# A change to a kernel

A Trainium2 kernel in Tile. Each change is traced through the code before it is run; then its result is given, and at the end why.

## The inputs

From the reference program:

~~~python
D_MODEL = 2048
BATCH = 1
SEQ = 256
DEPTH = 1
CHUNK = 64
NORM_EPS = 1e-6
GDN_HEADS = 8
GDN_HEAD_DIM = 128
GDN_WIDTH = GDN_HEADS * GDN_HEAD_DIM
GDN_CONV = 4
ATT_HEADS = 8
ATT_HEAD_DIM = 128
ATT_WIDTH = ATT_HEADS * ATT_HEAD_DIM
ATT_LEFT_CHUNKS = 8
BAND = (ATT_LEFT_CHUNKS + 1) * CHUNK
REL_MAX = 256
REL_SIZE = REL_MAX + CHUNK
D_FF = 5504
IN_SPLIT = (GDN_WIDTH, GDN_WIDTH, GDN_WIDTH, GDN_WIDTH, GDN_HEADS, GDN_HEADS,
            ATT_WIDTH, ATT_WIDTH, ATT_WIDTH, D_MODEL, D_MODEL)
IN_WIDTH = sum(IN_SPLIT)
kernel_name = "hybrid_gdn_chunkattn_macaron_block"
_drawn_inputs = setup_inputs
def setup_inputs(seed: int = 0) -> dict:
    key = jax.random.key(seed)
    ks = jax.random.split(key, 24)
    f32 = jnp.float32
    L = DEPTH
    nrm = lambda k, shape, fan_in: jax.random.normal(k, shape, f32) * (fan_in ** -0.5)
    gain = lambda k, shape: 1.0 + 0.02 * jax.random.normal(k, shape, f32)
    dt = jnp.exp(jax.random.uniform(ks[8], (L, GDN_HEADS), f32, math.log(1e-3), math.log(1e-1)))
    return {
        "x": jax.random.normal(ks[0], (BATCH, SEQ, D_MODEL), f32),
        "ffn1_norm": gain(ks[1], (L, D_MODEL)),
        "ffn1_w_gate": nrm(ks[2], (L, D_MODEL, D_FF), D_MODEL),
        "ffn1_w_up": nrm(ks[3], (L, D_MODEL, D_FF), D_MODEL),
        "ffn1_w_down": nrm(ks[4], (L, D_FF, D_MODEL), D_FF),
        "mix_norm": gain(ks[5], (L, D_MODEL)),
        "w_in": nrm(ks[6], (L, D_MODEL, IN_WIDTH), D_MODEL),
        "gdn_conv": nrm(ks[7], (L, GDN_CONV, 3 * GDN_WIDTH), GDN_CONV),
        "gdn_A_log": jnp.log(jax.random.uniform(ks[9], (L, GDN_HEADS), f32, 1.0, 16.0)),
        "gdn_dt_bias": dt + jnp.log(-jnp.expm1(-dt)),
        "gdn_out_norm": gain(ks[10], (L, GDN_HEAD_DIM)),
        "att_q_norm": gain(ks[11], (L, ATT_HEAD_DIM)),
        "att_k_norm": gain(ks[12], (L, ATT_HEAD_DIM)),
        "att_rel_bias": 0.1 * jax.random.normal(ks[13], (L, ATT_HEADS, REL_SIZE), f32),
        "w_branch_gdn": nrm(ks[14], (L, GDN_WIDTH, D_MODEL), GDN_WIDTH),
        "w_branch_att": nrm(ks[15], (L, ATT_WIDTH, D_MODEL), ATT_WIDTH),
        "w_out": nrm(ks[16], (L, D_MODEL, D_MODEL), D_MODEL),
        "ffn2_norm": gain(ks[17], (L, D_MODEL)),
        "ffn2_w_gate": nrm(ks[18], (L, D_MODEL, D_FF), D_MODEL),
        "ffn2_w_up": nrm(ks[19], (L, D_MODEL, D_FF), D_MODEL),
        "ffn2_w_down": nrm(ks[20], (L, D_FF, D_MODEL), D_FF),
    }
def setup_inputs(seed=0):
    import zlib
    import numpy as np
    out = dict(_drawn_inputs(seed))
    spreads = {}
    factors = {'ffn1_norm': 5.903,
     'mix_norm': 5.132,
     'gdn_out_norm': 8.0,
     'att_q_norm': 8.0,
     'att_k_norm': 8.0,
     'att_rel_bias': 29.238,
     'ffn2_norm': 22.304}
    for name, (base, spread) in spreads.items():
        noise = np.random.default_rng([zlib.crc32(name.encode()), seed]).standard_normal(out[name].shape)
        drawn = base * np.exp(spread * noise) if base else spread * noise
        out[name] = __import__('jax').numpy.asarray(drawn.astype(out[name].dtype))
    for name, factor in factors.items():
        out[name] = (out[name] * factor).astype(out[name].dtype)
    return out
~~~

## The kernel

This version passes the check below. Parts that the changes do not touch are left out, as marked.

~~~python
from collections import deque
from contextlib import ExitStack
from itertools import chain
import numpy as np
import concourse.bass as bass
import concourse.tile as tile
from concourse import mybir
from concourse._compat import with_exitstack
F32 = mybir.dt.float32
F32R = mybir.dt.float32r
AF = mybir.ActivationFunctionType
ALU = mybir.AluOpType
AX = mybir.AxisListType
P = 128
T = 256
D = 2048
KD = D // P
FF = 5504
KF = FF // P
H = 8
W = H * P
EPS = 1e-6
BIG = 1e30
NB = 22
FAST = (0, 2, 5)
CHUNKS = ((0, 4), (4, 8), (8, 11))
B32 = 32
ZG = (352, 352, 336)
@with_exitstack
def block_kernel(ctx: ExitStack, tc: tile.TileContext, a: dict, out: bass.AP):
    nc = tc.nc
    PS = bass.MemoryType.PSUM
    cp = ctx.enter_context(tc.tile_pool(name="const", bufs=1))
    hp = ctx.enter_context(tc.tile_pool(name="heap", bufs=NB))
    tp = ctx.enter_context(tc.tile_pool(name="tmp", bufs=2))
    sp = ctx.enter_context(tc.tile_pool(name="small", bufs=1))
    dp = ctx.enter_context(tc.tile_pool(name="dram", bufs=1, space=bass.MemoryType.DRAM))
    accp = ctx.enter_context(tc.tile_pool(name="acc", bufs=4, space=PS))
    corep = ctx.enter_context(tc.tile_pool(name="core", bufs=4, space=PS))
    def heap(shape, dt, name):
        return hp.tile(shape, dt, tag="h", name=name)
    def acc_bank(name):
        return accp.tile([P, 512], F32, tag="acc", name=name)
    def core_bank(name):
        return corep.tile([P, 512], F32, tag="core", name=name)
    def f32(ap):
        return ap.bitcast(F32)
    vec = cp.tile([P, a["vec"].shape[1]], F32, name="vec")
    nc.sync.dma_start(vec, a["vec"])
    warm = cp.tile([P, 1], F32, name="warm")
# ... lines 51 to 53 left out
    xd = [[dp.tile([P, 512], F32, name=f"xd{d}{t}") for t in range(2)] for d in range(4)]
    def load_x(k, n):
        nc.sync.dma_start(xT[k // 8][:, k % 8 : k % 8 + n, :], a["x"][:, k : k + n, :])
    cst = cp.tile([P, 6, P], F32, name="cst")
    ident, upper, lower, m_lo, m_up, ones = (cst[:, i, :] for i in range(6))
    hd = cp.tile([P, 2, H], F32, name="hd")
    vcol = lambda i: vec[:, i : i + 1]
    V_N = (0, KD, 2 * KD)
    V_CONV = 3 * KD
    V_QN, V_KN, V_ON = (V_CONV + 96 + i for i in range(3))
    def rsqrt(dst, v, n, nm):
        s = tp.tile([P, 32], F32, name=f"rs_s{nm}", tag="su", bufs=4)[:, :n]
        r = tp.tile([P, 32], F32, name=f"rs_r{nm}", tag="su", bufs=4)[:, :n]
        nc.scalar.activation(s, v, AF.Sqrt)
        nc.vector.reciprocal(r, s)
        nc.vector.tensor_mul(s, r, r)
        nc.vector.tensor_mul(s, s, v)
        nc.vector.tensor_scalar(s, s, -0.5, 1.5, op0=ALU.mult, op1=ALU.add)
        nc.vector.tensor_mul(dst, r, s)
    later = deque()
    def after(n, fn):
        later.append([n, fn])
    def tick():
        for job in later:
            job[0] -= 1
        while later and later[0][0] <= 0:
            later.popleft()[1]()
    def flush():
        while later:
            later.popleft()[1]()
    def split_to(hi, lo, src):
        nc.scalar.copy(hi, src)
        nc.vector.tensor_sub(lo, src, f32(hi))
    def turn(src, n, name):
        for c0 in range(0, n, 2):
            ps = core_bank(f"{name}_{c0}")
            m = min(2, n - c0)
            for c in range(m):
                for t in range(2):
                    nc.tensor.transpose(
                        ps[:, c * T + t * P : c * T + (t + 1) * P], src(t)[:, (c0 + c) * P : (c0 + c + 1) * P], ident
                    )
            yield c0, m, ps[:, : m * T].rearrange("p (c t) -> p c t", c=m)
    class Xr:
        def __init__(self, nm, wi, fast=()):
            self.nm, self.wi, self.fast = nm, wi, fast
            self.blk, self.half = {}, None
            self.acc = sp.tile([P, 2, 4], F32, name=f"ssq{nm}", tag="ssq", bufs=2)
            self.rn = sp.tile([P, 2], F32, name=f"rn{nm}", tag="rn", bufs=2)
        def place(self, j):
            if j in self.fast:
                self.blk[j] = heap([P, 2, 8, P], F32R, f"xf{self.nm}_{j}")
            elif self.half is None:
                self.half = heap([P, 2, 2, 4, P], F32R, f"xr{self.nm}_{j}")
                self.blk[j] = self.half[:, 0]
            else:
                self.blk[j], self.half = self.half[:, 1], None
            return self.blk[j]
        def w(self, j, i):
            return vcol(V_N[self.wi] + 2 * j + i)
        def plain(self, j, src):
            b = self.place(j)
            for i in range(2):
                hi, lo = (b[:, s, 2 * i : 2 * i + 2, :].rearrange("p t x -> p (t x)") for s in range(2))
                nc.scalar.activation(hi, src(i), AF.Copy, scale=self.w(j, i))
                nc.vector.scalar_tensor_tensor(lo, src(i), self.w(j, i), f32(hi), op0=ALU.mult, op1=ALU.subtract)
        def sums(self, a, s):
            nc.vector.tensor_add(s[:, 0], a[:, 1], a[:, 3])
            nc.vector.tensor_sub(s[:, 1], s[:, 0], a[:, 0])
            nc.vector.tensor_sub(s[:, 2], a[:, 0], a[:, 1])
            nc.vector.tensor_sub(s[:, 3], a[:, 2], s[:, 1])
        def scale(self, j, src, a):
            for i in range(2):
                nc.scalar.activation(
                    a[:, 2 * i : 2 * i + 2, :].rearrange("p t x -> p (t x)"), src(i), AF.Copy, scale=self.w(j, i)
                )
        def more(self, j, src, blocks=slice(4, 8)):
            a, s = (wide(f"x{x}{self.nm}{j}").rearrange("p (b x) -> p b x", x=P) for x in "as")
            self.scale(j, src, a)
            self.sums(a, s)
            for b, v in ((0, a), (4, s)):
                if b >= blocks.start:
                    split_to(self.blk[j][:, 0, b : b + 4], self.blk[j][:, 1, b : b + 4], v)
        def add(self, j, src):
            if j in self.fast:
                self.place(j)
                self.more(j, src, slice(0, 8))
            else:
                self.plain(j, src)
        def turn(self, g, xs):
            for c0, m, ps in turn(lambda t: xs[t], 4, f"xt{self.nm}{g}"):
                self.add(2 * g + c0 // 2, lambda i: ps[:, i, :])
        def square(self, g, xs):
            for t in range(2):
                sq = wide(f"sq{self.nm}_{g}{t}")
                nc.scalar.activation(sq, xs[t], AF.Square, accum_out=self.acc[:, t, g : g + 1])
        def finish(self):
            v = sp.tile([P, 2], F32, name=f"nv{self.nm}", tag="nv", bufs=2)
            nc.vector.reduce_sum(v, self.acc, axis=AX.X)
            nc.vector.tensor_scalar(v, v, 1.0 / D, EPS, op0=ALU.mult, op1=ALU.add)
            rsqrt(self.rn, v, 2, f"n{self.nm}")
        def sums_of(self, j, i):
            return [self.blk[j][:, s, i] for s in range(2)]
        def st(self, k, t):
            return self.sums_of(k // 2, 2 * (k % 2) + t)
    def quads(blk):
        return lambda k, t: [blk[k // 4][:, k % 4, s, t * P : (t + 1) * P] for s in range(2)]
    def t_pieces(src, c0, nt, k0, k1):
        for k in range(k0, k1, 2):
            e = min(k + 2, k1)
            yield src[c0 : c0 + nt, :, k * P : e * P].rearrange("c p x -> p c x"), nt, e - k
    def n_pieces(src, n, kt):
        per = 1024 // n
        for k in range(0, kt, per):
            e = min(k + per, kt)
            yield src[:, k * n : e * n], n, e - k
    FG = [(c, min(4, KF - c)) for c in range(0, KF, 4)]
    def fast_pairs(f, i):
        return () if f == "1" and i == 0 else FAST
    def plan():
        for f in "12":
            for a0, a1 in CHUNKS:
                for i in range(a0, a1):
                    c, m = FG[i]
                    for j, gu in enumerate(zip(*(t_pieces(a[w + f], c, m, 0, KD) for w in ("wg", "wu")))):
                        yield j in fast_pairs(f, i), gu
                for d in range(4):
                    yield from twos(t_pieces(a["wd" + f], 4 * d, 4, FG[a0][0], sum(FG[a1 - 1])))
            if f == "2":
                return
            yield from twos(mixing())
    def twos(pieces):
        for p in pieces:
            yield False, (p, next(pieces))
    def mixing():
        c0 = 0
        for n in ZG:
            yield from n_pieces(a["wv"][:, c0 * KD : (c0 + n) * KD], n, KD)
            c0 += n
        for g in range(4):
            yield from n_pieces(a["wa"][g], 512, KD)
        for c in range(0, 24, 4):
            yield from t_pieces(a["wc"], c, 4, 0, KD)
        for d in range(4):
            yield from t_pieces(a["wbr"], KD + 4 * d, 4, 0, H)
        for d in range(4):
            yield from t_pieces(a["wgt"], KD + 4 * d, 4, 0, KD)
        for g in (4, 5):
            yield from n_pieces(a["wa"][g], 512, KD)
        for d in range(4):
            yield from t_pieces(a["wgt"], 4 * d, 4, 0, KD)
        for d in range(4):
            yield from t_pieces(a["wbr"], 4 * d, 4, 0, H)
        for d in range(4):
            yield from t_pieces(a["wo"], 4 * d, 4, 0, KD)
    weights = enumerate(plan())
    loaded, ready = deque(), deque()
    PREP, LOAD = 5, 2
    def load():
        i, (fast, pieces) = next(weights, (None, (None, None)))
        if pieces is None:
            return
        raw = heap([P, 2, 1024], F32, f"raw{i}")
        for at, (src, n, kk) in enumerate(pieces):
            if len(src.shape) == 3:
                nc.sync.dma_start(raw[:, at, : n * kk * P].rearrange("p (c x) -> p c x", c=n), src)
            else:
                nc.sync.dma_start(raw[:, at, : n * kk], src)
        loaded.append((i, fast, pieces, raw))
    def begin():
        while len(loaded) < 1 + LOAD and len(loaded) < left[0]:
            load()
        left[0] -= 1
        i, fast, pieces, raw = loaded.popleft()
        if not fast:
            out = []
            ms = [n * kk * (P if len(src.shape) == 3 else 1) for src, n, kk in pieces]
            cuts = [(slice(0, 2), ms[0])] if ms[0] == ms[1] else [(slice(at, at + 1), m) for at, m in enumerate(ms)]
            hl = [heap([P, 2, 1024], F32R, f"w{x}{i}") for x in "hl"]
            todo = [tuple(w[:, at, :m] for w in (*hl, raw)) for at, m in cuts]
            for hi, _, src in todo:
                nc.scalar.copy(hi, src)
            for at, (src, n, kk) in enumerate(pieces):
                if len(src.shape) == 3:
                    n *= P
                    cols = [w[:, at, : ms[at]].rearrange("p (c k x) -> p c k x", k=kk, x=P) for w in hl]
                    cols = [[w[:, :, j, :] for j in range(kk)] for w in cols]
                else:
                    cols = [[w[:, at, j * n : (j + 1) * n] for j in range(kk)] for w in hl]
                out.append((1, (*cols, n)))
            begun.append((todo, out))
            return
        n = pieces[0][1] * P
        s = heap([P, 4, n], F32, f"s{i}")
        w1 = heap([P, 2, 2 * n], F32R, f"w{i}")
        w2 = heap([P, 2, n], F32R, f"v{i}")
        R = raw[:, :, : 2 * n].rearrange("p b (c k x) -> p b c k x", k=2, x=P)
        S = s.rearrange("p b (c x) -> p b c x", x=P)
        nc.vector.tensor_sub(S[:, 0:2], R[:, 1].rearrange("p c k x -> p k c x"), R[:, :, :, 0])
        nc.vector.tensor_add(S[:, 2], S[:, 1], R[:, 0, :, 0])
        nc.vector.tensor_sub(S[:, 3], R[:, 0, :, 1], S[:, 2])
        col = lambda w: w.rearrange("p (c x) -> p c x", x=P)
        parts = [(w1[:, 0], w1[:, 1], raw[:, 0, : 2 * n]), (col(w2[:, 0]), col(w2[:, 1]), R[:, 1, :, 1])]
        for hi, lo, src in parts:
            nc.scalar.copy(hi, src)
        sh, sl = (heap([P, 4, n], F32R, f"s{x}{i}") for x in "hl")
        nc.scalar.copy(sh, s)
        parts.append((sh, sl, s))
        k = w1.rearrange("p s (c k x) -> p s c k x", k=2, x=P)
        w11, w21 = ([k[:, s, :, b, :] for s in range(2)] for b in range(2))
        t1, t3, t2, t4 = ((sh[:, b], sl[:, b]) for b in range(4))
        w22 = (w2[:, 0], w2[:, 1])
        prods = ((1, 0, w11), (2, 2, w21), (6, 5, t2), (7, 6, t3), (4, 3, t4), (5, 4, t1), (3, 7, w22))
        begun.append((parts, [(4, prods)]))
    begun = deque()
    taken = [0]
    def prepare():
        if not begun or (taken[0] and left[0]):
            begin()
        if len(begun) == 1 and taken[0] and left[0]:
            begin()
        todo, out = begun.popleft()
        for hi, lo, src in todo:
            nc.vector.tensor_sub(lo, src, f32(hi))
        ready.extend(out)
    left = [sum(1 for _ in plan())]
    def take_weights():
        tick()
        while sum(c for c, _ in ready) <= min(PREP, taken[0]) and (left[0] or begun):
            prepare()
        taken[0] += 1
        return ready.popleft()[1]
    def run(gen):
        for _ in gen:
            pass
    def weave(core, fill):
        for n in core:
            for _ in range(n):
                next(fill, None)
    def product(dst, act, wt, start, stop):
        (ah, al), (wh, wl) = act, wt
        dst = dst[:, : int(np.prod(wh.shape[1:]))]
        if len(wh.shape) == 3:
            dst = dst.rearrange("p (c x) -> p c x", x=P)
        nc.tensor.matmul(dst, ah, wh, start=start, stop=False)
        nc.tensor.matmul(dst, ah, wl, start=False, stop=False)
        nc.tensor.matmul(dst, al, wh, start=False, stop=stop)
    def gemm(pss, kt, st, n):
        run(gemm_steps(pss, kt, st, n))
    def gemm_steps(pss, kt, st, n):
        k = 0
        while k < kt:
            wh, wl, m = take_weights()
            assert m == n, (m, n)
            for w in zip(wh, wl):
                for t in range(2):
                    product(pss[t], st(k, t), w, k == 0, k == kt - 1)
                k += 1
            if k < kt:
                yield
    def pair(name):
        return [acc_bank(f"{name}{t}") for t in range(2)]
    def wide(name, n=512):
        return tp.tile([P, 512], F32, name=name, tag="w", bufs=8)[:, :n]
    def gate_up(nm, f, i, xr, jobs, feed):
        c, m = FG[i]
        n, fast = m * P, fast_pairs(f, i)
        size = {b: len(fast) for b in range(1, 9)}
        for b in (2, 3, 4, 8):
            size[b] += 2 * (KD // 2 - len(fast))
        size[8] -= len(fast)
        done = dict.fromkeys(size, 0)
        banks = {}
        def add(b, act, wt):
            if b not in banks:
                banks[b] = (acc_bank if b < 5 else core_bank)(f"pf{nm}_{c}_{b}")[:, :n]
            done[b] += 1
            product(banks[b], act, wt, done[b] == 1, done[b] == size[b])
        ev = {}
        idle = 0
        for j in range(KD // 2):
            if j in fast:
                ps = take_weights()
                for at, (b, i7, w) in enumerate(ps):
                    add(b, xr.sums_of(j, i7), w)
                    if at == 3:
                        tick()
            else:
                for s in range(2):
                    wh, wl, _ = take_weights()
                    if feed and s == 0:
                        feed(j)
                    for k, w in enumerate(zip(wh, wl)):
                        for t in range(2):
                            add((2, 4, 3, 8)[2 * s + t], xr.st(2 * j + k, t), w)
                    idle += 1
                    if idle > 3 and jobs:
                        jobs.popleft()()
            if fast and j == fast[-1]:
                idle = 1
                g0, u0, g1, u1 = (wide(f"e{nm}_{c}_{x}", n) for x in range(4))
                nc.scalar.copy(g0, banks[1])
                nc.vector.tensor_add(u0, banks[6], g0)
                nc.vector.tensor_add(g1, banks[7], u0)
                nc.vector.tensor_add(u1, banks[5], g1)
                nc.vector.tensor_add(u0, banks[5], u0)
                ev = {2: g0, 3: u0, 4: g1, 8: u1}
        if i == 0:
            xr.finish()
        gs = [ev.get(b) if fast else wide(f"g{nm}_{c}{b}", n) for b in (2, 4)]
        us = [ev.get(b) if fast else wide(f"u{nm}_{c}{b}", n) for b in (3, 8)]
        src = dict(banks)
        if fast:
            for b in (2, 3, 4, 8):
                nc.vector.tensor_add(ev[b], banks[b], ev[b])
            src = ev
        for t in range(2):
            sc = xr.rn[:, t : t + 1]
            nc.scalar.activation(gs[t], src[(2, 4)[t]], AF.Silu, scale=sc)
        for t in range(2):
            sc = xr.rn[:, t : t + 1]
            nc.vector.scalar_tensor_tensor(us[t], src[(3, 8)[t]], sc, gs[t], op0=ALU.mult, op1=ALU.mult)
        return us
    def ffn(nm, xr, nxt, feed=None):
        f = "1" if feed else "2"
        jobs = deque()
        def hidden(hb, us, m, c0):
            for c, mm, ps in turn(lambda t: us[t][:, c0 * P :], min(2, m - c0), f"{hb.name}_{c0}"):
                dst = hb[:, c0 : c0 + mm]
                split_to(dst[:, :, 0, :], dst[:, :, 1, :], ps)
        for a0, a1 in CHUNKS:
            hid = []
            for i in range(a0, a1):
                m = FG[i][1]
                us = gate_up(nm, f, i, xr, jobs, feed if i == 0 else None)
                hb = heap([P, 4, 2, T], F32R, f"hid{nm}_{i}")
                hid.append(hb)
                for c0 in range(0, m, 2):
                    jobs.append(lambda hb=hb, us=us, m=m, c0=c0: hidden(hb, us, m, c0))
            n = 3
            while jobs:
                after(n, jobs.popleft())
                n += 1
            last = a1 == len(FG)
            for d in range(4):
                pd = pair(f"pd{nm}_{a0}{d}")
                xs = fetch(d, f"{nm}{a0}")
                gemm(pd, sum(FG[a1 - 1]) - FG[a0][0], quads(hid), 512)
                for t in range(2):
                    nc.vector.scalar_tensor_tensor(xs[t], pd[t], 0.5, xs[t], op0=ALU.mult, op1=ALU.add)
                if not last:
                    put(xs, d)
                elif nxt:
                    norm(nxt, d, xs)
                elif d < 3:
                    after(3, lambda d=d, xs=xs: store(d, xs))
                else:
                    store(d, xs)
    def fetch(d, nm):
        xs = [wide(f"x{nm}_{d}{t}") for t in range(2)]
        for t in range(2):
            nc.sync.dma_start(xs[t], xd[d][t])
        return xs
    def put(xs, d):
        for t in range(2):
            nc.sync.dma_start(xd[d][t], xs[t])
    def norm(nxt, d, xs):
        put(xs, d)
        nxt.square(d, xs)
        after(3, lambda: nxt.turn(d, xs))
    def store(d, xs):
        for c0, m, ps in turn(lambda t: xs[t], 4, f"yt{d}"):
            y = wide(f"y{d}{c0}").rearrange("p (c t) -> p c t", c=m)
            if c0:
                nc.vector.tensor_copy(y, ps)
            else:
                nc.scalar.copy(y, ps)
            nc.sync.dma_start(out[:, 4 * d + c0 : 4 * d + c0 + m, :], y)
    def attention_project(xr, ab):
        nat = {nm: heap([P, 2, H, P], F32, f"att_{nm}") for nm in "qkv"}
        flat = nat["v"].rearrange("p t h d -> p t (h d)")
        c0 = 0
        for g, n in enumerate(ZG):
            pss = pair(f"pav{g}")
            gemm(pss, KD, xr.st, n)
            if g == 0:
                xr.finish()
            m = min(n, W - c0)
            for t in range(2):
                sc = xr.rn[:, t : t + 1]
                nc.scalar.activation(flat[:, t, c0 : c0 + m], pss[t][:, :m], AF.Copy, scale=sc)
                if m < n:
                    nc.scalar.activation(
                        ab[:, :, t, :], pss[t][:, m:n].rearrange("p (i h) -> p i h", i=2), AF.Copy, scale=sc
                    )
            c0 += n
        for i, nm in enumerate("qk"):
            for g in range(2):
                pss = pair(f"pa{nm}{g}")
                gemm(pss, KD, xr.st, 512)
                for t in range(2):
                    nc.scalar.activation(
                        nat[nm][:, t, 4 * g : 4 * g + 4, :], pss[t].rearrange("p (h d) -> p h d", h=4),
                        AF.Copy, scale=xr.rn[:, t : t + 1],
                    )
        return nat
    def attention(nat, ob):
        bias = heap([P, 2, H, P], F32, "att_bias")
        nc.sync.dma_start(bias, a["bias"])
        nc.vector.memset(bias[0:64, 0, :, 64:128], -BIG)
        ss = sp.tile([P, 2, 2, H], F32, name="att_ss")
        for i, nm in enumerate("qk"):
            sqb = heap([P, 2, H, P], F32, f"asq{nm}")
            for t in range(2):
# ... lines 468 to 471 left out
        v = sp.tile([P, 2, 2, H], F32, name="att_v")
        nc.vector.tensor_scalar(v, ss, 1.0 / P, EPS, op0=ALU.mult, op1=ALU.add)
        r = sp.tile([P, 2, 2, H], F32, name="att_r")
        flat = lambda t: t.rearrange("p i t h -> p (i t h)")
        rsqrt(flat(r), flat(v), 32, "att")
        nc.vector.tensor_scalar_mul(r[:, 0], r[:, 0], P**-0.5)
        qk = sp.tile([P, 1], F32, name="att_qk")
        nc.vector.tensor_mul(qk, vcol(V_QN), vcol(V_KN))
        tr = {}
        yield 3
        for i, nm in enumerate("qk"):
            for t in range(2):
                nc.vector.tensor_mul(
# ... lines 485 to 504 left out
        def scores(i, t, h0):
# ... lines 506 to 515 left out
            mx = sp.tile([P, hn], F32, name=f"mx{i}", tag="mx", bufs=3)
            nc.vector.tensor_reduce(mx, s, axis=AX.X, op=ALU.max, negate=True)
            den = sp.tile([P, hn], F32, name=f"den{i}", tag="den", bufs=3)
# ... lines 519 to 521 left out
        def turn(i, t, h0):
            hn, den = 4 // (t + 1), dens[i]
            s = scr[:, i % 2].rearrange("p (h k) -> p h k", h=hn)
            nc.vector.reciprocal(den, den)
            for j in range(hn):
                nc.vector.tensor_scalar_mul(s[:, j, :], s[:, j, :], den[:, j : j + 1])
            pt = core_bank(f"apt{i}")
            for j in range(4):
                nc.tensor.transpose(pt[:, j * P : (j + 1) * P], scr[:, i % 2, j * P : (j + 1) * P], ident)
            nc.scalar.copy(scr[:, 2 + i % 2], pt)
        def values(i, t, h0):
            hn = 4 // (t + 1)
            pT = scr[:, 2 + i % 2].rearrange("p (h a k) -> p h a k", h=hn, k=P)
            po = core_bank(f"ao{i}")
            for j in range(hn):
                for b in range(t + 1):
                    nc.tensor.matmul(
                        po[:, j * P : (j + 1) * P], vn[:, b, h0 + j, :], pT[:, j, b, :], start=(b == 0), stop=(b == t)
                    )
            dst = ob[h0 // 4][:, h0 % 4 : h0 % 4 + hn, :, t * P : (t + 1) * P]
            split_to(dst[:, :, 0, :], dst[:, :, 1, :], po[:, 0 : hn * P].rearrange("p (h k) -> p h k", h=hn))
        n = len(groups)
        for i in range(n + 2):
            for lag, stage in enumerate((scores, turn, values)):
                if 0 <= i - lag < n:
                    stage(i - lag, *groups[i - lag])
            yield 3
    def gdn_project(xr, blk):
        def convolve(i, hh, s):
            b = blk["qkv"[i]]
            for c0, m, ps in turn(lambda t: s[t], 4, f"ct{i}{hh}"):
                for c in range(m):
                    h = 4 * hh + c0 + c
                    y = b[:, h, :]
                    cw = lambda j: vcol(V_CONV + 4 * (8 * i + h) + j)
                    nc.scalar.activation(y, ps[:, c, :], AF.Copy, scale=cw(3))
                    for j in range(1, 4):
                        nc.vector.scalar_tensor_tensor(
                            y[:, j:], ps[:, c, : T - j], cw(3 - j), y[:, j:], op0=ALU.mult, op1=ALU.add
                        )
            y = b[:, 4 * hh : 4 * hh + 4, :]
            nc.scalar.activation(y, y, AF.Silu)
        for i, nm in enumerate("qkv"):
            blk[nm] = heap([P, H, T], F32, f"gdn_{nm}")
            for hh in range(2):
                pss = pair(f"pc{i}{hh}")
                yield from gemm_steps(pss, KD, xr.st, 512)
                s = [wide(f"c{i}{hh}{t}") for t in range(2)]
                for t in range(2):
                    nc.scalar.activation(s[t], pss[t], AF.Copy, scale=xr.rn[:, t : t + 1])
                after(3, lambda i=i, hh=hh, s=s: convolve(i, hh, s))
                yield
    def small(nm):
        return sp.tile([P, 2, H], F32, name=f"gs_{nm}")
    def gdn_decay(ab, dec):
        u = small("u")
        for t in range(2):
            nc.vector.tensor_add(u[:, t], ab[:, 0, t], hd[:, 1])
        e, den, s1, s2, pl = (small(n) for n in ("e", "den", "s1", "s2", "pl"))
        nc.scalar.activation(e, u, AF.Abs)
        nc.scalar.activation(e, e, AF.Exp, scale=-1.0)
        nc.vector.tensor_scalar_add(den, e, 2.0)
        nc.vector.reciprocal(den, den)
        nc.vector.tensor_mul(s1, e, den)
        nc.vector.tensor_mul(s2, s1, s1)
        nc.vector.tensor_scalar(pl, s2, 2.0 / 17, 2.0 / 15, op0=ALU.mult, op1=ALU.add)
        for c in (13, 11, 9, 7, 5, 3, 1):
            nc.vector.tensor_mul(pl, pl, s2)
# ... lines 590 to 593 left out
        al = sp.tile([P, H], F32, name="gs_al")
        nc.scalar.activation(al, hd[:, 0], AF.Exp)
        g = small("g")
        for t in range(2):
            nc.vector.scalar_tensor_tensor(g[:, t], u[:, t], -1.0, al, op0=ALU.mult, op1=ALU.mult)
        beta = small("beta")
        nc.scalar.activation(beta, ab[:, 1], AF.Exp, scale=-1.0)
        nc.vector.tensor_scalar_add(beta, beta, 1.0)
        nc.vector.reciprocal(beta, beta)
        pG = core_bank("pG")
        for t in range(2):
            nc.tensor.matmul(pG[:, t * H : (t + 1) * H], upper, g[:, t], start=True, stop=True)
        nc.tensor.matmul(pG[:, 2 * H : 3 * H], lower, g[:, 0], start=True, stop=True)
        G = small("G")
        nc.vector.tensor_copy(G.rearrange("p t h -> p (t h)"), pG[:, 0 : 2 * H])
        eL = sp.tile([P, H], F32, name="gs_eL")
        nc.scalar.activation(eL, pG[:, 2 * H : 3 * H], AF.Exp)
        eG = small("eG")
        nc.scalar.activation(eG, G, AF.Exp)
        yield 2
        pT = core_bank("pGT")
        nc.tensor.transpose(pT[0:16, 0:P], G.rearrange("p t h -> p (t h)"), ident)
        GT = sp.tile([16, P], F32, name="gdn_GT")
        nc.vector.tensor_copy(GT, pT[0:16, 0:P])
        gd = dp.tile([16, P], F32, name="gdn_G")
        nc.sync.dma_start(gd, GT)
        dec.update(beta=beta, G=G, eG=eG, eL=eL, gd=gd)
    def gdn_core(blk, dec, res):
        QT, KT, VT = blk["q"], blk["k"], blk["v"]
        beta, G, eG, eL, gd = (dec[n] for n in ("beta", "G", "eG", "eL", "gd"))
        Gb = heap([P, 2, H, P], F32, "gdn_Gb")
        nc.sync.dma_start(Gb.rearrange("p t h j -> p (t h) j"), gd.partition_broadcast(P))
        yield 1
        ss = sp.tile([P, 2, 2, H], F32, name="gdn_ss")
        kd = sp.tile([P, H, P], F32, name="gdn_kd")
        sqb = heap([P, 4, 4, P], F32, "gdn_sq")
        for i, src in enumerate((KT, QT)):
            for t in range(2):
                for hh in range(2):
                    ps = core_bank(f"psq{i}{t}{hh}")
                    for j in range(4):
                        nc.tensor.transpose(ps[:, j * P : (j + 1) * P], src[:, 4 * hh + j, t * P : (t + 1) * P], ident)
                    if i == 0 and t == 0:
                        for j in range(4):
                            h = 4 * hh + j
                            nc.scalar.activation(kd[:, h], ps[:, j * P : (j + 1) * P], AF.Copy, scale=eL[:, h : h + 1])
                    sq = sqb[:, 2 * t + hh]
                    nc.scalar.activation(sq, ps.rearrange("p (h d) -> p h d", h=4), AF.Square)
                    nc.vector.reduce_sum(ss[:, i, t, 4 * hh : 4 * hh + 4], sq, axis=AX.X)
                    yield (t + hh) % 2
        qe = small("qe")
        nc.vector.tensor_scalar(qe, ss[:, 1], EPS, P * EPS, op0=ALU.add, op1=ALU.mult)
        kv = small("kv")
        nc.vector.tensor_scalar_add(kv, ss[:, 0], EPS)
# ... lines 648 to 650 left out
        nc.vector.tensor_mul(brk, beta, rk)
        nc.vector.scalar_tensor_tensor(nbr2, brk, -1.0, rk, op0=ALU.mult, op1=ALU.mult)
        nc.vector.tensor_mul(nbg, nbr2, eG)
        E1 = heap([P, 2, H, P], F32, "gdn_E1")
        E2 = heap([P, 2, H, P], F32, "gdn_E2")
        for t in range(2):
            for hh in range(2):
                for j in range(4):
                    h = 4 * hh + j
                    sl = Gb[:, t, h]
                    gc = G[:, t, h : h + 1]
                    nc.vector.scalar_tensor_tensor(E1[:, t, h], sl, gc, m_lo, op0=ALU.subtract, op1=ALU.max)
                    nc.vector.scalar_tensor_tensor(E2[:, t, h], sl, gc, m_up, op0=ALU.subtract, op1=ALU.min)
                yield 1
        for t in range(2):
            nc.scalar.activation(E1[:, t], E1[:, t], AF.Exp, scale=-1.0)
            nc.scalar.activation(E2[:, t], E2[:, t], AF.Exp)
        tk = lambda B, h, t: B[:, h, t * P : (t + 1) * P]
        grp = lambda ps: ps.rearrange("p (h d) -> p h d", h=4)
        units = lambda B: B.rearrange("p t h d -> p (t h) d")
        lw = heap([P, 2, B32 * B32], F32, "gdn_lw")
        ls = heap([P, 4, 512], F32, "gdn_ls")
        Xl = ls[:, 0].rearrange("p (c i) -> p c i", i=B32)
        nc.sync.dma_start(Xl, a["xid"])
        halves = lambda n: [(slice(b, b + n), slice(b + n, b + 2 * n)) for b in range(0, P, 2 * n)]
        strips = [slice(b, b + B32) for b in range(0, P, B32)]
        for t in range(2):
            for hh in range(2):
                ps = core_bank(f"pkk{t}{hh}")
                for j in range(4):
                    h = 4 * hh + j
                    nc.tensor.matmul(ps[:, j * P : (j + 1) * P], tk(KT, h, t), tk(KT, h, t), start=True, stop=True)
                for j in range(4):
                    h = 4 * hh + j
                    nc.vector.scalar_tensor_tensor(
                        E1[:, t, h], ps[:, j * P : (j + 1) * P], nbr2[:, t, h : h + 1], E1[:, t, h],
                        op0=ALU.mult, op1=ALU.mult,
                    )
                yield 1
        A = units(E1)
        Dp = lw[:, 0].rearrange("p (j a u) -> p j a u", a=2, u=2 * H)
        L = lw[:, 1].rearrange("p (j i) -> p j i", i=B32)
        for n, b in enumerate(strips):
            src = A[b, :, b].rearrange("p u j -> p j u").unsqueeze(2).to_broadcast([B32, B32, 2, 2 * H])
            if n % 2:
                nc.vector.tensor_copy(Dp[b], src)
            else:
                nc.scalar.copy(Dp[b], src)
        yield 3
        nc.vector.transpose(lw[:, 1], lw[:, 0])
# ... lines 701 to 709 left out
        Tt = heap([P, 2 * H, P], F32, "gdn_T")
        nc.gpsimd.memset(Tt, 0.0)
        tiles = (slice(0, H), slice(H, 2 * H))
        pk = {}
# ... lines 714 to 720 left out
        yield 1
        def block(b, us):
            return ls[b, 1].rearrange("p (c a u) -> p u a c", a=2, u=2 * H)[:, us]
        R = ls[:, 2].rearrange("p (u c) -> p u c", c=64)
        Q = ls[:, 3].rearrange("p (u c) -> p u c", c=64)
# ... lines 726 to 771 left out
        S = QT[:, :, 0:P]
# ... lines 773 to 827 left out
        res[:] = o, ro
    def z_project(xr, res):
        z = heap([P, 2, H, P], F32, "gdn_z")
        for g in range(2):
            pss = pair(f"pz{g}")
            yield from gemm_steps(pss, KD, xr.st, 512)
            for t in range(2):
                nc.scalar.activation(
                    z[:, t, 4 * g : 4 * g + 4, :], pss[t].rearrange("p (h d) -> p h d", h=4),
                    AF.Silu, scale=xr.rn[:, t : t + 1],
                )
            yield
        res.append(z)
# ... lines 841 to 860 left out
        xs = [wide(f"xs{k4}{t}") for t in range(2)]
# ... lines 862 to 877 left out
    xr1.plain(0, pair_of_x(0))
    def feed(s):
        if s < 7:
            xr1.plain(s + 1, pair_of_x(s + 1))
        if s < 6:
            load_x(2 * s + 4, 2)
        if s == 1:
            nc.sync.dma_start(cst, a["cst"])
        if s == 6:
            nc.sync.dma_start(hd, a["hd"].partition_broadcast(P))
        if s > 2 and s % 2:
            stand((s - 3) // 2)
        if s == 7:
            stand(3)
            for j in FAST:
                xr1.more(j, pair_of_x(j))
# ... lines 894 to 896 left out
    ab = sp.tile([P, 2, 2, H], F32, name="gdn_ab")
# ... lines 898 to 905 left out
    def branch_att():
        G1.extend(heap([P, D], F32, f"gate1{t}") for t in range(2))
        for d in range(4):
            pss = pair(f"pwb{d}")
            yield from gemm_steps(pss, H, quads(ob), 512)
            for t in range(2):
                nc.scalar.copy(G1[t][:, 512 * d : 512 * (d + 1)], pss[t])
            yield
# ... lines 914 to 935 left out
    def merged(d):
        mg.append(heap([P, 4, 2, T], F32R, f"mg{d}"))
        for c0, m, ps in turn(lambda t: G1[t][:, 512 * d : 512 * (d + 1)], 4, f"mt{d}"):
            dst = mg[d][:, c0 : c0 + m]
            split_to(dst[:, :, 0, :], dst[:, :, 1, :], ps)
# ... lines 941 to 948 left out
        after(2, lambda d=d: merged(d))
# ... lines 950 to 952 left out
        xs = fetch(d, "wo")
# ... lines 954 to 958 left out
_ORDER = ["x", "vec", "cst", "xid", "hd", "bias", "wg1", "wu1", "wd1", "wa", "wv", "wc", "wgt", "wbr", "wo", "wg2", "wu2", "wd2"]
def _tiles_t(w):
    k, c = w.shape
    return np.ascontiguousarray(
        w.reshape(k // P, P, c // P, P).transpose(2, 1, 0, 3).reshape(c // P, P, k)
    )
def _tiles_n(w, n):
    k, c = w.shape
    return np.ascontiguousarray(
        w.reshape(k // P, P, c // n, n).transpose(2, 1, 0, 3).reshape(c // n, P, (k // P) * n)
    )
# ... lines 970 to 984 left out
    one = {k: np.asarray(v)[0] for k, v in i.items()}
    cols = lambda v: v.reshape(-1, P).T
# ... lines 987 to 1011 left out
        m["wd" + n] = _tiles_t(one[f + "_w_down"])
    return m
def kernel(**inputs):
# ... lines 1015 to 1019 left out
    for name in _ORDER:
        args[name] = nc.dram_tensor(name, m[name].shape, mybir.dt.from_np(m[name].dtype), kind="ExternalInput").ap()
    out = nc.dram_tensor("y", (P, KD, T), F32, kind="ExternalOutput").ap()
# ... lines 1023 to 1028 left out
~~~

## The check

Each version is built for the chip and then run in the instruction-level simulator with its race detector on. The run must end, and the outputs must be finite and agree with the reference within bounds. A version can fail by a data race, a semaphore race, a deadlock, NaN or inf, wrong values, a read of memory that it has not written, or a refusal by the build. The simulator fills memory that was never written with NaN and refuses most reads of bytes that still belong to an earlier tile. Tile gives a tile its slot at its first write; tiles of one tag take their slots in the order in which the code first writes them, while other ready work may be reordered; a deadlock over slots is found when the kernel is built.

## Change 1, to the kernel above

~~~diff
--- before.py
+++ after.py
@@ -21,8 +21,9 @@
 W = H * P
 EPS = 1e-6
 BIG = 1e30
-NB = 22
+NB = 23
 FAST = (0, 2, 5)
+DOWN = (2, 4, 6)
 CHUNKS = ((0, 4), (4, 8), (8, 11))
 B32 = 32
 ZG = (352, 352, 336)
@@ -94,12 +95,19 @@
                         ps[:, c * T + t * P : c * T + (t + 1) * P], src(t)[:, (c0 + c) * P : (c0 + c + 1) * P], ident
                     )
             yield c0, m, ps[:, : m * T].rearrange("p (c t) -> p c t", c=m)
+    def act_sums(a, s):
+        a0, a1, b0, b1 = a
+        nc.vector.tensor_add(s[:, 0], a1, b1)
+        nc.vector.tensor_sub(s[:, 1], s[:, 0], a0)
+        nc.vector.tensor_sub(s[:, 2], a0, a1)
+        nc.vector.tensor_sub(s[:, 3], b0, s[:, 1])
     class Xr:
         def __init__(self, nm, wi, fast=()):
             self.nm, self.wi, self.fast = nm, wi, fast
             self.blk, self.half = {}, None
             self.acc = sp.tile([P, 2, 4], F32, name=f"ssq{nm}", tag="ssq", bufs=2)
             self.rn = sp.tile([P, 2], F32, name=f"rn{nm}", tag="rn", bufs=2)
+            self.half_rn = sp.tile([P, 2], F32, name=f"rh{nm}", tag="rh", bufs=2)
         def place(self, j):
             if j in self.fast:
                 self.blk[j] = heap([P, 2, 8, P], F32R, f"xf{self.nm}_{j}")
@@ -117,11 +125,6 @@
                 hi, lo = (b[:, s, 2 * i : 2 * i + 2, :].rearrange("p t x -> p (t x)") for s in range(2))
                 nc.scalar.activation(hi, src(i), AF.Copy, scale=self.w(j, i))
                 nc.vector.scalar_tensor_tensor(lo, src(i), self.w(j, i), f32(hi), op0=ALU.mult, op1=ALU.subtract)
-        def sums(self, a, s):
-            nc.vector.tensor_add(s[:, 0], a[:, 1], a[:, 3])
-            nc.vector.tensor_sub(s[:, 1], s[:, 0], a[:, 0])
-            nc.vector.tensor_sub(s[:, 2], a[:, 0], a[:, 1])
-            nc.vector.tensor_sub(s[:, 3], a[:, 2], s[:, 1])
         def scale(self, j, src, a):
             for i in range(2):
                 nc.scalar.activation(
@@ -130,7 +133,7 @@
         def more(self, j, src, blocks=slice(4, 8)):
             a, s = (wide(f"x{x}{self.nm}{j}").rearrange("p (b x) -> p b x", x=P) for x in "as")
             self.scale(j, src, a)
-            self.sums(a, s)
+            act_sums([a[:, b] for b in range(4)], s)
             for b, v in ((0, a), (4, s)):
                 if b >= blocks.start:
                     split_to(self.blk[j][:, 0, b : b + 4], self.blk[j][:, 1, b : b + 4], v)
@@ -170,6 +173,8 @@
     FG = [(c, min(4, KF - c)) for c in range(0, KF, 4)]
     def fast_pairs(f, i):
         return () if f == "1" and i == 0 else FAST
+    def down_pairs(a0, a1):
+        return DOWN if sum(FG[a1 - 1]) - FG[a0][0] == 16 else ()
     def plan():
         for f in "12":
             for a0, a1 in CHUNKS:
@@ -177,8 +182,15 @@
                     c, m = FG[i]
                     for j, gu in enumerate(zip(*(t_pieces(a[w + f], c, m, 0, KD) for w in ("wg", "wu")))):
                         yield j in fast_pairs(f, i), gu
-                for d in range(4):
-                    yield from twos(t_pieces(a["wd" + f], 4 * d, 4, FG[a0][0], sum(FG[a1 - 1])))
+                k0, k1 = FG[a0][0], sum(FG[a1 - 1])
+                cols = lambda d: t_pieces(a["wd" + f], 4 * d, 4, k0, k1)
+                if down_pairs(a0, a1):
+                    for d in (0, 2):
+                        for j, ab in enumerate(zip(cols(d), cols(d + 1))):
+                            yield j in down_pairs(a0, a1), ab
+                else:
+                    for d in range(4):
+                        yield from twos(cols(d))
             if f == "2":
                 return
             yield from twos(mixing())
@@ -315,9 +327,7 @@
         return [acc_bank(f"{name}{t}") for t in range(2)]
     def wide(name, n=512):
         return tp.tile([P, 512], F32, name=name, tag="w", bufs=8)[:, :n]
-    def gate_up(nm, f, i, xr, jobs, feed):
-        c, m = FG[i]
-        n, fast = m * P, fast_pairs(f, i)
+    def seven(nm, n, fast, act, jobs=(), feed=None):
         size = {b: len(fast) for b in range(1, 9)}
         for b in (2, 3, 4, 8):
             size[b] += 2 * (KD // 2 - len(fast))
@@ -326,7 +336,7 @@
         banks = {}
         def add(b, act, wt):
             if b not in banks:
-                banks[b] = (acc_bank if b < 5 else core_bank)(f"pf{nm}_{c}_{b}")[:, :n]
+                banks[b] = (acc_bank if b < 5 else core_bank)(f"p{nm}_{b}")[:, :n]
             done[b] += 1
             product(banks[b], act, wt, done[b] == 1, done[b] == size[b])
         ev = {}
@@ -335,7 +345,7 @@
             if j in fast:
                 ps = take_weights()
                 for at, (b, i7, w) in enumerate(ps):
-                    add(b, xr.sums_of(j, i7), w)
+                    add(b, act(j, i7), w)
                     if at == 3:
                         tick()
             else:
@@ -345,62 +355,85 @@
                         feed(j)
                     for k, w in enumerate(zip(wh, wl)):
                         for t in range(2):
-                            add((2, 4, 3, 8)[2 * s + t], xr.st(2 * j + k, t), w)
+                            add((2, 4, 3, 8)[2 * s + t], act(j, 2 * k + t), w)
                     idle += 1
-                    if idle > 3 and jobs:
+                    if idle > 3 and jobs and j > max(fast, default=-1):
                         jobs.popleft()()
             if fast and j == fast[-1]:
                 idle = 1
-                g0, u0, g1, u1 = (wide(f"e{nm}_{c}_{x}", n) for x in range(4))
+                g0, u0, g1, u1 = (wide(f"e{nm}_{x}", n) for x in range(4))
                 nc.scalar.copy(g0, banks[1])
                 nc.vector.tensor_add(u0, banks[6], g0)
                 nc.vector.tensor_add(g1, banks[7], u0)
                 nc.vector.tensor_add(u1, banks[5], g1)
                 nc.vector.tensor_add(u0, banks[5], u0)
                 ev = {2: g0, 3: u0, 4: g1, 8: u1}
+        if not fast:
+            return banks
+        for b in (2, 3, 4, 8):
+            nc.vector.tensor_add(ev[b], banks[b], ev[b])
+        return ev
+    def gate_up(nm, f, i, xr, jobs, feed):
+        c, m = FG[i]
+        n, fast = m * P, fast_pairs(f, i)
+        src = seven(f"f{nm}_{c}", n, fast, xr.sums_of, jobs, feed)
         if i == 0:
             xr.finish()
-        gs = [ev.get(b) if fast else wide(f"g{nm}_{c}{b}", n) for b in (2, 4)]
-        us = [ev.get(b) if fast else wide(f"u{nm}_{c}{b}", n) for b in (3, 8)]
-        src = dict(banks)
-        if fast:
-            for b in (2, 3, 4, 8):
-                nc.vector.tensor_add(ev[b], banks[b], ev[b])
-            src = ev
-        for t in range(2):
-            sc = xr.rn[:, t : t + 1]
-            nc.scalar.activation(gs[t], src[(2, 4)[t]], AF.Silu, scale=sc)
-        for t in range(2):
-            sc = xr.rn[:, t : t + 1]
-            nc.vector.scalar_tensor_tensor(us[t], src[(3, 8)[t]], sc, gs[t], op0=ALU.mult, op1=ALU.mult)
+            nc.vector.tensor_scalar_mul(xr.half_rn, xr.rn, 0.5)
+        gs = [src[b] if fast else wide(f"g{nm}_{c}{b}", n) for b in (2, 4)]
+        us = [src[b] if fast else wide(f"u{nm}_{c}{b}", n) for b in (3, 8)]
+        for t in range(2):
+            nc.scalar.activation(gs[t], src[(2, 4)[t]], AF.Silu, scale=xr.rn[:, t : t + 1])
+        for t in range(2):
+            nc.vector.scalar_tensor_tensor(
+                us[t], src[(3, 8)[t]], xr.half_rn[:, t : t + 1], gs[t], op0=ALU.mult, op1=ALU.mult
+            )
         return us
     def ffn(nm, xr, nxt, feed=None):
         f = "1" if feed else "2"
         jobs = deque()
-        def hidden(hb, us, m, c0):
+        def hidden(hb, us, m, c0, more):
             for c, mm, ps in turn(lambda t: us[t][:, c0 * P :], min(2, m - c0), f"{hb.name}_{c0}"):
                 dst = hb[:, c0 : c0 + mm]
                 split_to(dst[:, :, 0, :], dst[:, :, 1, :], ps)
+                if more is not None:
+                    s = wide(f"s{hb.name}_{c0}").rearrange("p (b x) -> p b x", x=P)
+                    b = ps.rearrange("p c (t x) -> p (c t) x", x=P)
+                    nc.scalar.copy(s[:, 2], b[:, 1])
+                    act_sums([b[:, 0], s[:, 2], b[:, 2], b[:, 3]], s)
+                    split_to(more[:, 0], more[:, 1], s)
         for a0, a1 in CHUNKS:
-            hid = []
+            hid, fast, sums, half = [], down_pairs(a0, a1), {}, None
             for i in range(a0, a1):
                 m = FG[i][1]
                 us = gate_up(nm, f, i, xr, jobs, feed if i == 0 else None)
                 hb = heap([P, 4, 2, T], F32R, f"hid{nm}_{i}")
                 hid.append(hb)
                 for c0 in range(0, m, 2):
-                    jobs.append(lambda hb=hb, us=us, m=m, c0=c0: hidden(hb, us, m, c0))
+                    j = 2 * (i - a0) + c0 // 2
+                    if j in fast:
+                        half = heap([P, 2, 2, 4, P], F32R, f"hs{nm}_{i}{j}") if half is None else half
+                        sums[j], half = (half[:, 0], half) if len(sums) % 2 == 0 else (half[:, 1], None)
+                    jobs.append(lambda hb=hb, us=us, m=m, c0=c0, s=sums.get(j): hidden(hb, us, m, c0, s))
             n = 3
             while jobs:
                 after(n, jobs.popleft())
                 n += 1
             last = a1 == len(FG)
+            act = quads(hid)
+            if fast:
+                block = lambda j, b: act(2 * j + b // 2, b % 2) if b < 4 else [sums[j][:, s, b - 4] for s in range(2)]
+                for d in (0, 2):
+                    ev = seven(f"d{nm}_{a0}{d}", 512, fast, block)
+                    for b, (dd, t) in {2: (0, 0), 3: (1, 0), 4: (0, 1), 8: (1, 1)}.items():
+                        nc.gpsimd.dma_start(xd[d + dd][t], ev[b], accum_op=ALU.add)
+                continue
             for d in range(4):
                 pd = pair(f"pd{nm}_{a0}{d}")
                 xs = fetch(d, f"{nm}{a0}")
-                gemm(pd, sum(FG[a1 - 1]) - FG[a0][0], quads(hid), 512)
+                gemm(pd, sum(FG[a1 - 1]) - FG[a0][0], act, 512)
                 for t in range(2):
-                    nc.vector.scalar_tensor_tensor(xs[t], pd[t], 0.5, xs[t], op0=ALU.mult, op1=ALU.add)
+                    nc.vector.tensor_add(xs[t], xs[t], pd[t])
                 if not last:
                     put(xs, d)
                 elif nxt:
@@ -625,7 +658,7 @@
         nc.sync.dma_start(Gb.rearrange("p t h j -> p (t h) j"), gd.partition_broadcast(P))
         yield 1
         ss = sp.tile([P, 2, 2, H], F32, name="gdn_ss")
-        kd = sp.tile([P, H, P], F32, name="gdn_kd")
+        kd = heap([P, H, P], F32, "gdn_kd")
         sqb = heap([P, 4, 4, P], F32, "gdn_sq")
         for i, src in enumerate((KT, QT)):
             for t in range(2):
~~~

### Trace

1. The hunks in order.
 - `NB = 23` gives the heap tag one more slot of 8 KiB, and `DOWN = (2, 4, 6)` is new.
 - `act_sums` replaces `Xr.sums`. `half_rn` (tag `rh`, 2 bufs, [P,2]) is added, and `more` calls `act_sums`.
 - `down_pairs` and `plan` change the order of the `wd` pieces for full chunks.
 - `gate_up` is cut into `seven` plus evacuation. The test for jobs gains `j > max(fast, default=-1)`, and `half_rn` carries the 0.5.
 - `hidden` gains `more`. It writes a `w` tile and half of an `hs` heap tile.
 - The down product of full chunks uses `seven`, then four accumulating GpSimd DMAs into `xd`. The last chunk uses `tensor_add`.
 - `kd` moves from the small pool to the heap.

2. Which chunks are fast? `FG[3]` is (12,4), so chunk (0,4) has 16 k-tiles. `FG[7]` is (28,4), so 32-16 is 16. `FG[10]` is (40,3), so 43-32 is 11 and `down_pairs` gives (). The `continue` is therefore never taken in the last chunk, and `norm` and `store` still run. The 8 pairs equal the `KD // 2` loop in `seven`.

3. Does the weight order match? `plan` yields for d in (0,2), j=0..7, the pieces (cols(d), cols(d+1)), each n=4, kk=2. A non-fast item gives two ready entries, d first, and `seven` takes s=0 then s=1. A fast item gives one entry of seven products. Per d pair that is 5*2+3 takes. `begin` forms `R` from 1024-column pieces, exactly as for gate and up with m=4. The last chunk keeps `twos`. The streams stay aligned.

4. Bank counts. Size is 3 for banks 1, 5, 6 and 7; 3+10=13 for 2, 3 and 4; and 10 for 8. The fast list names banks 1,2,6,7,4,5,3 once each. Non-fast items add 2 per pair to each of 2, 4, 3 and 8. Start and stop each fall on the first and last product, and each group has its own bank, so no start flag clears another group's bits.

5. Activation indices. `block(j, b)` for b<4 is `act(2*j + b//2, b%2)`: b=0..3 are (k0,t0), (k0,t1), (k1,t0), (k1,t1), the order of `Xr`. Blocks 4..7 read `sums[j][:, s, b-4]`. `act_sums` computes a1+b1, minus a0, a0-a1, b0-s1, the old formulas with a[:,2]=b0 and a[:,3]=b1. Output map: s=0 goes to banks 2 and 4 (t0, t1 of d), s=1 to 3 and 8 (d+1). The dictionary `{2:(0,0),3:(1,0),4:(0,1),8:(1,1)}` agrees.

6. Does `hidden` read two PSUM inputs in one Vector instruction? The Trainium skill's PSUM page says the second would be read as zeros. The copy puts b[:,1] in `s[:, 2]`. Then s0 = s2 + b3, s1 = s0 - b0, s2 = b0 - s2, s3 = b2 - s1: one PSUM input each. `s[:, 2]` is overwritten only by the third, after its last use as a1, and in and out are the same elements. Closed by `nc.scalar.copy(s[:, 2], b[:, 1])`.

7. Are the hidden sums written before use? j=2 comes from i=a0+1, j=4 from a0+2, j=6 from a0+3. The first `hs` tile holds sums 2 and 4, the second holds 6 in half 0. In `gate_up`, idle is 1 at j=5, so j=6 gives 2 and 3 and j=7 gives 4 and 5: two jobs, just the two that the previous i appended. The last two jobs get counts 3 and 4. The down pass ticks twice at j=0 and twice at j=1, so both run before j=2. Sums 6 and k-tiles 12 and 13 are first read at j=6, k-tiles 14 and 15 at j=7. Half 1 of the second `hs` tile is never read.

8. Core banks. At j=0 of the down pass bank 8 opens (one core slot), and the hidden transposes use another. Banks 6, 7 and 5 open at j=2, after both jobs. In `gate_up` jobs start after j=5, when 5, 6 and 7 have evacuations emitted before them. With `jobs=()` nothing is popped. At most four core slots are needed; acc needs banks 1..4.

9. Tag `w`, 8 slots. At j=7 of gate_up: two old `us`, four `ev`, one `s`, seven in all. The d=0 and d=2 passes give 4+4 `ev`, each released by its own DMA, which needs only `xd`. No later first write is required.

10. Heap slots: can a first write wait for ever? Held for the down pass: xr 3+3=6, hid 4, hs 2, sum 12. Ready weights can be released by their products. Worst unready set, when `sl` of a fast item is first written: raw, s, w1, w2, sh, sl (6), the next non-fast item's raw and high part (2), two loaded raws. That is 10, total 22, under 23. With N7 before the next F0: raw, h, l of N7, five of F0, two raws, 10 again. The count closes for the down pass. In gdn, `kd` takes one slot and 22 remain for the rest, the old number.

11. Space, in bytes. Heap 23*8192=188416, `w` 16384, `su` 512. Const: 608+32+3072+64=3776. Printed small tiles come to about 2.4 KiB with `rh`. Total is about 212000, against about 208 KiB. The margin is about 1 KiB, with a few small tiles in omitted lines. Growth is 8192-4096+64. The limit is given only as about 208 KiB, so this stays narrow but is not shown to fail.

12. The factor 0.5. `half_rn` is written after `xr.finish()` at i=0 and read by every later `us`. The silu keeps `rn`. Both down forms then add without 0.5. The mixing `Xr` never writes its `half_rn` and never reads it, so it takes no slot.

13. The accumulating DMA. The DMA page of the Trainium skill allows accumulate only from GpSimd and warns that it must wait for any earlier access of the same bytes. `nc.gpsimd.dma_start(xd[d + dd][t], ev[b], accum_op=ALU.add)` is on GpSimd, fp32 to fp32. The destination is a Tile DRAM tile, so the earlier write, the second chunk's accumulate and the last chunk's `fetch` are ordered by tracked dependencies. The four targets of one pass are distinct tiles. The writer of `xd` in `stand` is omitted, but the old chunk 0 fetched the same tiles, all `stand` calls ending at s=7.

14. `ev` adds now precede `xr.finish()`. They need no `rn`, and silu follows it. The move of `kd` keeps its shape and its scalar writes.

15. Weighing: no step reaches a fault. The riskiest new access is the accumulate into `xd`, closed by the dependencies on the DRAM tile. The SBUF total and the heap count are the thin margins. The forecast is that the version passes, with a build refusal for space the main alternative.

Verdict before the run: it passes the check (chance of passing: 79 in 100).

### Result

The version passed the check. It also gave the right result on a Trainium2 chip.

## Why change 1 passed

A near version was refused by the build:

~~~text
AssertionError: tensor_tensor: in0 and in1 cannot both be in PSUM; an instruction reads at most one non-scalar input from PSUM (copy one to SBUF first)
  line 360, in seven: jobs.popleft()()
  line 414, in <lambda>: jobs.append(lambda hb=hb, us=us, m=m, c0=c0, s=sums.get(j): hidden(hb, us, m, c0, s))
  line 400, in hidden: act_sums(ps.rearrange("p c (t x) -> p (c t) x", x=P), s)
  line 99, in act_sums: nc.vector.tensor_add(s[:, 0], a[:, 1], a[:, 3])
~~~

From that version to this one:

~~~diff
--- before.py
+++ after.py
@@ -22,5 +22,5 @@
 EPS = 1e-6
 BIG = 1e30
-NB = 22
+NB = 23
 FAST = (0, 2, 5)
 DOWN = (2, 4, 6)
@@ -97,8 +97,9 @@
             yield c0, m, ps[:, : m * T].rearrange("p (c t) -> p c t", c=m)
     def act_sums(a, s):
-        nc.vector.tensor_add(s[:, 0], a[:, 1], a[:, 3])
-        nc.vector.tensor_sub(s[:, 1], s[:, 0], a[:, 0])
-        nc.vector.tensor_sub(s[:, 2], a[:, 0], a[:, 1])
-        nc.vector.tensor_sub(s[:, 3], a[:, 2], s[:, 1])
+        a0, a1, b0, b1 = a
+        nc.vector.tensor_add(s[:, 0], a1, b1)
+        nc.vector.tensor_sub(s[:, 1], s[:, 0], a0)
+        nc.vector.tensor_sub(s[:, 2], a0, a1)
+        nc.vector.tensor_sub(s[:, 3], b0, s[:, 1])
     class Xr:
         def __init__(self, nm, wi, fast=()):
@@ -133,5 +134,5 @@
             a, s = (wide(f"x{x}{self.nm}{j}").rearrange("p (b x) -> p b x", x=P) for x in "as")
             self.scale(j, src, a)
-            act_sums(a, s)
+            act_sums([a[:, b] for b in range(4)], s)
             for b, v in ((0, a), (4, s)):
                 if b >= blocks.start:
@@ -357,5 +358,5 @@
                             add((2, 4, 3, 8)[2 * s + t], act(j, 2 * k + t), w)
                     idle += 1
-                    if idle > 3 and jobs:
+                    if idle > 3 and jobs and j > max(fast, default=-1):
                         jobs.popleft()()
             if fast and j == fast[-1]:
@@ -398,5 +399,7 @@
                 if more is not None:
                     s = wide(f"s{hb.name}_{c0}").rearrange("p (b x) -> p b x", x=P)
-                    act_sums(ps.rearrange("p c (t x) -> p (c t) x", x=P), s)
+                    b = ps.rearrange("p c (t x) -> p (c t) x", x=P)
+                    nc.scalar.copy(s[:, 2], b[:, 1])
+                    act_sums([b[:, 0], s[:, 2], b[:, 2], b[:, 3]], s)
                     split_to(more[:, 0], more[:, 1], s)
         for a0, a1 in CHUNKS:
@@ -656,5 +659,5 @@
         yield 1
         ss = sp.tile([P, 2, 2, H], F32, name="gdn_ss")
-        kd = sp.tile([P, H, P], F32, name="gdn_kd")
+        kd = heap([P, H, P], F32, "gdn_kd")
         sqb = heap([P, 4, 4, P], F32, "gdn_sq")
         for i, src in enumerate((KT, QT)):
~~~

The pair sums come straight from the transpose bank `ps`, so `act_sums` could easily take two PSUM operands. The unguarded forms are `tensor_add(s[:, 0], a[:, 1], a[:, 3])` and `tensor_sub(s[:, 2], a[:, 0], a[:, 1])`. The near version did this from `hidden`, and the build stopped at the first with "in0 and in1 cannot both be in PSUM". The rule comes from that message. The Trainium skill's PSUM page agrees: a Vector instruction takes at most one tensor input from PSUM, and a second reads as zeros with no error.

Here `nc.scalar.copy(s[:, 2], b[:, 1])` puts the one block that meets another PSUM block into SBUF. The list `[b[:, 0], s[:, 2], b[:, 2], b[:, 3]]` then leaves one PSUM input in each of the four operations. The copy survives until its last use, because `s[:, 2]` is overwritten only by the third operation, element over element. The call in `more` was never at risk, since its `a` is an SBUF tile from `wide`.

The near version's other differences (`NB`, the `j > max(fast, default=-1)` test, `kd` in the heap) are not judged by this pair: its build ended at the operand check, in a job popped under the old test.

The trace in hindsight. Step 6 decided it: it counted one PSUM input per operation and checked when `s[:, 2]` is overwritten. The run settles the two thin margins: the 22 of 23 heap slots in step 10 and the roughly 1 KiB of space in step 11, which recounts to about 212000 bytes of about 208 KiB. Step 11 leaned on left-out small tiles, and step 13 on the left-out writer of `xd` in `stand`. The ordering of the accumulating DMAs held in the check, and the chip's result was right.

To carry over. When a helper written for SBUF operands is reused on a PSUM bank, count the PSUM tensor inputs of each Vector instruction in it. If one block is first copied into the output tile, check that it is read for the last time before, or in the same element positions as, its overwrite.
